# A change to a kernel

A Trainium2 kernel in Tile. Each change is traced through the code before it is run; then its result is given, and at the end why.

## The inputs

From the reference program:

~~~python
D_MODEL = 2048
BATCH = 1
SEQ = 256
DEPTH = 1
PLE_DIM = 256
D_MIX = D_MODEL
MLSTM_HEADS = 4
MLSTM_HEAD_DIM = (D_MIX // 2) // MLSTM_HEADS
MLSTM_WIDTH = MLSTM_HEADS * MLSTM_HEAD_DIM
MLSTM_CHUNK = 64
FOX_HEADS = 8
FOX_HEAD_DIM = (D_MIX - MLSTM_WIDTH) // FOX_HEADS
FOX_WIDTH = FOX_HEADS * FOX_HEAD_DIM
FOX_BLOCK = 128
D_FF = ((8 * D_MODEL // 3 + 255) // 256) * 256
CONV_WIDTH = 3
EPS = 1e-6
IN_SIZES = (MLSTM_WIDTH, MLSTM_WIDTH, MLSTM_WIDTH, MLSTM_WIDTH, MLSTM_HEADS, MLSTM_HEADS,
            FOX_WIDTH, FOX_WIDTH, FOX_WIDTH, FOX_HEADS)
IN_TOTAL = sum(IN_SIZES)
kernel_name = "hymba_style_mlstm_fox_convffn_ple"
_drawn_inputs = setup_inputs
def setup_inputs(seed: int = 0) -> dict:
    key = jax.random.key(seed)
    ks = jax.random.split(key, 20)
    nrm = jax.random.normal
    f32 = jnp.float32
    x = nrm(ks[0], (BATCH, SEQ, D_MODEL), f32)
    p = nrm(ks[1], (DEPTH, BATCH, SEQ, PLE_DIM), f32)
    mix_norm_g = 1.0 + 0.02 * nrm(ks[2], (DEPTH, D_MODEL), f32)
    w_in = nrm(ks[3], (DEPTH, D_MODEL, IN_TOTAL), f32) * D_MODEL ** -0.5
    m_i_bias = 0.1 * nrm(ks[4], (DEPTH, MLSTM_HEADS), f32)
    m_f_bias = jnp.linspace(3.0, 6.0, MLSTM_HEADS, dtype=f32)[None, :] + 0.01 * nrm(ks[5], (DEPTH, MLSTM_HEADS), f32)
    mlstm_gate_bias = jnp.concatenate([m_i_bias, m_f_bias], axis=-1)
    mlstm_out_g = 1.0 + 0.02 * nrm(ks[6], (DEPTH, MLSTM_WIDTH), f32)
    fox_q_g = 1.0 + 0.02 * nrm(ks[7], (DEPTH, FOX_HEAD_DIM), f32)
    fox_k_g = 1.0 + 0.02 * nrm(ks[8], (DEPTH, FOX_HEAD_DIM), f32)
    fox_f_bias = jnp.linspace(1.0, 5.0, FOX_HEADS, dtype=f32)[None, :] + 0.01 * nrm(ks[9], (DEPTH, FOX_HEADS), f32)
    w_out = nrm(ks[10], (DEPTH, D_MIX, D_MODEL), f32) * D_MIX ** -0.5
    ffn_norm_g = 1.0 + 0.02 * nrm(ks[11], (DEPTH, D_MODEL), f32)
    w_up = nrm(ks[12], (DEPTH, D_MODEL, 2 * D_FF), f32) * D_MODEL ** -0.5
    conv_w = nrm(ks[13], (DEPTH, CONV_WIDTH, D_FF), f32) * CONV_WIDTH ** -0.5
    conv_b = 0.02 * nrm(ks[14], (DEPTH, D_FF), f32)
    w_down = nrm(ks[15], (DEPTH, D_FF, D_MODEL), f32) * D_FF ** -0.5
    ple_norm_g = 1.0 + 0.02 * nrm(ks[16], (DEPTH, D_MODEL), f32)
    w_ple_gate = nrm(ks[17], (DEPTH, D_MODEL, D_MODEL), f32) * D_MODEL ** -0.5
    w_ple_proj = nrm(ks[18], (DEPTH, PLE_DIM, D_MODEL), f32) * PLE_DIM ** -0.5
    return {"x": x, "p": p, "mix_norm_g": mix_norm_g, "w_in": w_in,
            "mlstm_gate_bias": mlstm_gate_bias, "mlstm_out_g": mlstm_out_g,
            "fox_q_g": fox_q_g, "fox_k_g": fox_k_g, "fox_f_bias": fox_f_bias,
            "w_out": w_out, "ffn_norm_g": ffn_norm_g, "w_up": w_up, "conv_w": conv_w,
            "conv_b": conv_b, "w_down": w_down, "ple_norm_g": ple_norm_g,
            "w_ple_gate": w_ple_gate, "w_ple_proj": w_ple_proj}
def setup_inputs(seed=0):
    import zlib
    import numpy as np
    out = dict(_drawn_inputs(seed))
    spreads = {}
    factors = {'mlstm_out_g': 7.57,
     'fox_q_g': 8.0,
     'fox_k_g': 8.0,
     'ffn_norm_g': 4.192,
     'conv_b': 5.95,
     'ple_norm_g': 8.0}
    for name, (base, spread) in spreads.items():
        noise = np.random.default_rng([zlib.crc32(name.encode()), seed]).standard_normal(out[name].shape)
        drawn = base * np.exp(spread * noise) if base else spread * noise
        out[name] = __import__('jax').numpy.asarray(drawn.astype(out[name].dtype))
    for name, factor in factors.items():
        out[name] = (out[name] * factor).astype(out[name].dtype)
    return out
~~~

## The kernel

This version passes the check below. Parts that the changes do not touch are left out, as marked.

~~~python
from collections import deque
from contextlib import ExitStack
import concourse.bass as bass
import concourse.tile as tile
from concourse import mybir
from concourse._compat import with_exitstack
from concourse.masks import make_identity
F32 = mybir.dt.float32
F32R = mybir.dt.float32r
AF = mybir.ActivationFunctionType
ALU = mybir.AluOpType
AX = mybir.AxisListType
P = 128
S = 256
NT = S // P
# ... lines 16 to 28 left out
GATED = 1032
# ... lines 30 to 58 left out
):
# ... lines 60 to 62 left out
    sm = ctx.enter_context(tc.tile_pool(name="small", bufs=1))
# ... lines 64 to 67 left out
    mp = mixers.enter_context(tc.tile_pool(name="mix", bufs=1))
# ... lines 69 to 80 left out
    g1 = mp.tile([16, P], F32, name="g1")
# ... lines 82 to 94 left out
    vrows = mp.tile([42, P], F32, name="vrows")
# ... lines 96 to 113 left out
    def load_conv(mp):
        def gen():
            cs = mp.tile([P, 512], F32, tag="qk", name="cs", bufs=2)
# ... lines 117 to 157 left out
    def squares(name):
        return mp.tile([P, NT, 4, 128], F32, tag="sq", name=name)
# ... lines 160 to 167 left out
    def gather(y, name):
        c = mp.tile([P, NT * 4, 128], F32, tag="col", name=name)
# ... lines 170 to 176 left out
    def columns(yz, dst, k0, gain):
        c, start = yz
        while not since(7, start):
# ... lines 180 to 190 left out
    def pull(n):
        while n > 0 and side:
# ... lines 193 to 208 left out
    def run_stream(blocks, pulls, more, ramp=False):
        nb = len(blocks)
        held, used = set(), {}
# ... lines 212 to 236 left out
        for i in range(-RAW, nb):
            ahead = min(AHEAD_SPLIT, 1 + i // 2) if ramp else AHEAD_SPLIT
            while True:
# ... lines 240 to 297 left out
    def pair_group(w, actT, c0, n, order, tags, S_of, evac, added, combined, ks=tuple(range(KD)), hold=0):
# ... lines 299 to 308 left out
        def plain(i):
            k = ks[i]
            def fn(hi, lo):
                if i == first:
                    st.update({(t, h): bank(tags[0], f"pg{t}{h}") for t in range(NT) for h in range(2)})
# ... lines 314 to 329 left out
        def seven(r):
            k0, k1 = ks[2 * r], ks[2 * r + 1]
            def S(i):
# ... lines 333 to 346 left out
            def fn2(hi, lo):
                three(st[0, 0][:, :n], *left(k1, 0), half(hi, 0), half(lo, 0))
                three(st[0, 1][:, :n], *S(4), half(hi, 1), half(lo, 1))
# ... lines 350 to 355 left out
            def fn3(hi, lo):
                sum_of(5, S(1), half(hi, 0), half(lo, 0))
                sum_of(7, S(3), half(hi, 1), half(lo, 1))
# ... lines 359 to 364 left out
            def fn4(hi, lo):
                sum_of(6, S(2), half(hi, 1), half(lo, 1))
# ... lines 367 to 374 left out
    def sums_of(u, f, t):
        a11, a12 = u[:, 0, 0:P], u[:, 1, 0:P]
        dve.tensor_sub(f[:, 1::2], u[:, 0].rearrange("p (i c) -> p i c", c=P), u[:, :, P:S])
# ... lines 378 to 381 left out
    class Tiles:
# ... lines 383 to 391 left out
        def __getitem__(self, idx):
            k, i = idx[1], 0
            n = (k.start if isinstance(k, slice) else k)
            while n >= FRONT[i]:
# ... lines 396 to 402 left out
    with mixers:
        tri = mp.tile([P, P], F32, name="tri")
# ... lines 405 to 407 left out
        mk_q = mp.tile([P, 3 * P], F32, name="mk_q")
        mk_k = mp.tile([P, 3 * P], F32, name="mk_k")
# ... lines 410 to 441 left out
        def zbuf(name):
            return mp.tile([P, NT, GATED], F32, tag="zb", name=name, bufs=3)
# ... lines 444 to 449 left out
        def get(name):
            def f():
                if name not in z:
                    z[name] = zbuf(name)
                return z[name]
            return f
        def after(f, *jobs):
            def h(t, b):
                f(t, b)
                if t == NT - 1:
                    for j in jobs:
                        j()
            return h
        def fox_norm(name, off):
            def gen():
                zz = z[name]
                ss = sm.tile([P, NT * FH], F32, name=f"ss_{name}")
                for t in range(NT):
                    for h in range(FH):
                        junk = sm.tile([P, 512], F32, tag="junk", name="junk")[:, :FD]
                        act.activation(junk, zz[:, t, off + h * FD : off + (h + 1) * FD], AF.Square,
                                       accum_out=ss[:, t * FH + h : t * FH + h + 1])
                        if h % 2 == 1:
                            yield
                r = sm.tile([P, NT * FH], F32, name=f"r_{name}")
                rsqrt_mean(r, ss, FD)
                yield
                for t in range(NT):
                    v = zz[:, t, off : off + 1024].rearrange("p (h d) -> p h d", h=FH)
                    dve.tensor_mul(v, v, r[:, t * FH : (t + 1) * FH].unsqueeze(2).broadcast_to([P, FH, FD]))
                    yield
                if name == "fk":
                    qk_squares(0)
            side.append(gen())
        qkz = {}
        def qk_squares(pair):
            if pair % 2:
                y, c_ = squares("qky"), mp.tile([P, NT * 4, 128], F32, tag="col", name="qkz")
            else:
                v = spare[:, 2048:4096] if pair else mqT.rearrange("p g a c -> p (g a c)")
                y = v[:, 0:1024].rearrange("p (t b c) -> p t b c", t=NT, b=4)
                c_ = v[:, 1024:2048].rearrange("p (a c) -> p a c", c=P)
            for c, (zz, off) in enumerate(((z["fq"], 8), (z["fk"], 0))):
                for t in range(NT):
                    square(y, t, 2 * c, zz[:, t, off + pair * 256 : off + (pair + 1) * 256])
            move(y, c_)
            qkz[pair] = c_, done[0]
        g = {}
        gate_steps = []
        def gate_math():
            def gen():
                y = gates[:, :, 4:16]
                dve.tensor_copy(gates[:, :, 0:8], z["fq"][:, :, 0:8])
                dve.tensor_copy(gates[:, :, 8:16], z["fv"][:, :, 1024:1032])
                dve.tensor_add(gates, gates, gbias.unsqueeze(1).broadcast_to([P, NT, 16]))
                yield
                t = [sm.tile([P, NT, 12], F32, name=f"gt{i}") for i in range(5)]
                dve.scalar_tensor_tensor(out=t[0], in0=y, scalar=-1.0, in1=y, op0=ALU.mult, op1=ALU.max)
                act.activation(t[1], t[0], AF.Exp, scale=-1.0)
                act.activation(t[2], t[1], AF.Ln, bias=1.0)
                yield
                dve.tensor_scalar_add(t[3], t[1], 1.0)
                dve.scalar_tensor_tensor(out=t[0], in0=t[3], scalar=-1.0, in1=t[1], op0=ALU.add, op1=ALU.subtract)
                dve.reciprocal(t[4], t[3])
                yield
                dve.tensor_mul(t[0], t[0], t[4])
                dve.tensor_sub(t[2], t[2], t[0])
                lf = sm.tile([P, NT, 12], F32, name="lf")
                dve.scalar_tensor_tensor(out=lf, in0=y, scalar=0.0, in1=t[2], op0=ALU.min, op1=ALU.subtract)
                yield
                bk = bank("aux", "Fp")
                pe.matmul(bk[:, 0:12], tri, lf[:, 0, :], start=True, stop=True)
                pe.matmul(bk[:, 12:24], tri, lf[:, 1, :], start=True, stop=False)
                pe.matmul(bk[:, 12:24], ones, lf[:, 0, :], start=False, stop=True)
                Fs = sm.tile([P, NT, 12], F32, name="Fs")
                dve.tensor_copy(Fs, bk[:, 0:24].rearrange("p (t c) -> p t c", t=NT))
                yield
                aF = sm.tile([P, NT, 12], F32, name="aF")
                dve.tensor_sub(aF[:, :, 0:4], gates[:, :, 0:4], Fs[:, :, 0:4])
                dve.tensor_copy(aF[:, :, 4:12], Fs[:, :, 4:12])
                bk = bank("aux", "aFp")
                for tt in range(NT):
                    pe.transpose(bk[:12, tt * P : (tt + 1) * P], aF[:, tt, :], ident)
                aFT = mp.tile([P, 512], F32, tag="qk", name="aFT", bufs=2)[:12, :S]
                dve.tensor_copy(aFT, bk[:12, :S])
# ... lines 535 to 540 stand in the diff
                                       op0=ALU.max, op1=ALU.max)
                kept_rows("M", M)
                bk = bank("aux", "Mp")
                for tt in range(NT):
                    pe.transpose(bk[:, tt * 4 : (tt + 1) * 4], M[:, tt * P : (tt + 1) * P], ident[:4, :4])
                m = sm.tile([P, NT, 4], F32, name="m")
# ... lines 547 to 553 stand in the diff
        def kept_rows(name, rows):
            n = rows.shape[0]
            kept[name] = kp.tile([n, S], F32, name=f"kept{name}")
            pool.dma_start(out=kept[name], in_=rows)
        def row(name, h):
            t = ready[name, h] = mp.tile([P, S], F32, tag="row", name=f"row{name}", bufs=2)
            pool.dma_start(out=t, in_=kept[name][h : h + 1].broadcast_to([P, S]))
        taken, out_done = set(), set()
# ... lines 562 to 568 stand in the diff
                    while h // 2 not in qkz or not since(7, qkz[h // 2][1]):
                        yield
                    w = qkz[h // 2][0].rearrange("p a (c h j) -> p h c a j", c=2, h=2)[:, h % 2]
                    qk = mp.tile([P, 512], F32, tag="qk", name="qk", bufs=2)
                    for c, g_ in ((0, g_fq), (1, g_fk)):
                        act.activation(qk[:, c * 256 : (c + 1) * 256].rearrange("p (a j) -> p a j", j=32),
                                       w[:, c], AF.Copy, scale=g_)
                    taken.add(h)
                    if h ^ 1 in taken and h // 2 + 2 < FH // 2:
                        qk_squares(h // 2 + 2)
                    yield
                    fb = ready.pop(("F", 4 + h))
                    if h + 2 < FH:
                        row("F", 6 + h)
                    B = mp.tile([P, 384], F32, tag="B", name="B", bufs=2)
                    Fs = g["Fs"]
                    dve.scalar_tensor_tensor(out=B[:, 0:128], in0=fb[:, 0:128], scalar=Fs[:, 0, 4 + h : 5 + h],
                                             in1=mk_q[:, 0:128], op0=ALU.subtract, op1=ALU.add)
                    dve.scalar_tensor_tensor(out=B[:, 128:384], in0=fb[:, 0:256], scalar=Fs[:, 1, 4 + h : 5 + h],
                                             in1=mk_q[:, 128:384], op0=ALU.subtract, op1=ALU.add)
                    yield
                    sb = bank("aux", "sc")
                    pe.matmul(sb[:, 0:128], qk[:, 0:128], qk[:, 256:384], start=True, stop=True)
                    pe.matmul(sb[:, 128:384], qk[:, 128:256], qk[:, 256:512], start=True, stop=True)
                    L = mp.tile([P, 384], F32, tag="L", name="L", bufs=2)
                    dve.scalar_tensor_tensor(out=L, in0=sb[:, 0:384], scalar=-scale, in1=B,
                                             op0=ALU.mult, op1=ALU.add)
                    mn = sm.tile([P, NT], F32, tag="mn", name="mn", bufs=2)
                    dve.tensor_reduce(out=mn[:, 0:1], in_=L[:, 0:128], axis=AX.X, op=ALU.min)
                    dve.tensor_reduce(out=mn[:, 1:2], in_=L[:, 128:384], axis=AX.X, op=ALU.min)
                    yield
                    rs = sm.tile([P, NT], F32, tag="rs", name="rs", bufs=2)
                    for t, sl in ((0, slice(0, 128)), (1, slice(128, 384))):
                        act.activation(L[:, sl], L[:, sl], AF.Exp, scale=-1.0, bias=mn[:, t : t + 1],
                                       accum_out=rs[:, t : t + 1])
                    rr = sm.tile([P, NT], F32, tag="rr", name="rr", bufs=2)
                    dve.reciprocal(rr, rs)
                    for t, sl in ((0, slice(0, 128)), (1, slice(128, 384))):
                        dve.tensor_scalar_mul(L[:, sl], L[:, sl], rr[:, t : t + 1])
                    yield
                    pt = bank("aux", "pt")
                    for c in range(3):
                        pe.transpose(pt[:, c * P : (c + 1) * P], L[:, c * P : (c + 1) * P], ident)
                    PT = mp.tile([P, 384], F32, tag="PT", name="PT", bufs=2)
                    act.copy(PT, pt[:, 0:384])
                    yield
                    ob = bank("aux", "ob")
                    hs = slice(h * FD, (h + 1) * FD)
                    pe.matmul(ob[:, 0:256], zv[:, 0, hs], PT[:, 0:256], start=True, stop=False)
                    pe.matmul(ob[:, 128:256], zv[:, 1, hs], PT[:, 256:384], start=False, stop=True)
                    split_T(catT[:, 8 + h, :], ob[:, 0:256])
                    out_done.add(h)
                    yield
            qk_squares(1)
            side.append(gen(range(0, FH, 2)))
            side.append(gen(range(1, FH, 2)))
        mqT = mp.tile([P, 2, NT * 4, P], F32, name="mqT")
        mkT = mp.tile([P, 8, S], F32, name="mkT")
        mk_in = set()
        def mk_columns(grp, zk, start):
            while not since(9 + 3 * grp, start):
                yield
            act.copy(mkT[:, 4 * grp : 4 * grp + 4].rearrange("p k (a j) -> p k a j", j=32),
                     zk[:, grp].rearrange("p a (k j) -> p k a j", j=32))
            mk_in.add(grp)
            yield
        def mk_group():
            v = mqT.rearrange("p g a c -> p (g a c)").rearrange("p (t c) -> p t c", t=NT)
            zk = spare[:, 2048:4096].rearrange("p (g a c) -> p g a c", g=2, c=P)
            def evac(t, h, b):
                act.activation(v[:, t, h * 512 : (h + 1) * 512], b, AF.Copy, scale=r1["t"][:, t : t + 1])
            def added():
                ys = [spare[:, i * BLK : (i + 1) * BLK].rearrange("p (t b c) -> p t b c", t=NT, b=4) for i in range(2)]
                for h in range(2):
                    for t in range(NT):
                        w_ = v[:, t, h * 512 : (h + 1) * 512]
                        dve.scalar_tensor_tensor(out=w_, in0=z_fox[2 * t + h], scalar=r1["t"][:, t : t + 1],
                                                 in1=w_, op0=ALU.mult, op1=ALU.add)
                for h in range(2):
                    for t in range(NT):
# ... lines 649 to 662 left out
        WT = {}
        def mlstm_scores():
            def gen():
                while len(taken) < FH or len(mk_in) < 2:
                    yield
                start = done[0]
                row("M", 0)
                while not since(2, start):
                    yield
                for h in range(MH):
                    mb = ready.pop(("M", h))
                    if h + 1 < MH:
                        row("M", h + 1)
                    Dp = mp.tile([P, 384], F32, tag="B", name="Dp", bufs=2)
                    aF = g["aF"]
                    dve.scalar_tensor_tensor(out=Dp[:, 0:256], in0=mb[:, 0:256], scalar=aF[:, 0, h : h + 1],
                                             in1=mk_k[:, 0:256], op0=ALU.subtract, op1=ALU.add)
                    dve.scalar_tensor_tensor(out=Dp[:, 256:384], in0=mb[:, 128:256], scalar=aF[:, 1, h : h + 1],
# ... lines 681 to 690 left out
                    W = mp.tile([P, 384], F32, tag="WT", name="WT", bufs=4)
                    dve.scalar_tensor_tensor(out=W, in0=sb[:, 0:384], scalar=MD ** -0.5, in1=Dp,
                                             op0=ALU.mult, op1=ALU.mult)
                    WT[h] = W
# ... lines 695 to 697 left out
        def mlstm_out():
            def gen():
                zv = z["mv"]
                for h in range(MH):
                    while h not in WT:
                        yield
                    W = WT[h]
# ... lines 705 to 718 left out
                    dve.tensor_max(dn, dn, g["em"][:, :, h])
# ... lines 720 to 730 left out
        def mlstm_gate(heads):
            def gen():
# ... lines 733 to 736 left out
                while len(out_done) < FH:
                    yield
                for h in heads:
                    while h not in ha:
# ... lines 741 to 792 left out
        at = len(blocks)
# ... lines 794 to 796 left out
        def make_S(r):
            d = mp.tile([P, 512], F32, tag="qk", name="Sd", bufs=2).rearrange("p (k c) -> p k c", c=256)
# ... lines 799 to 801 left out
            S_h[r] = mp.tile([P, 4, 256], F32R, tag=("sq", "col")[r], name=f"S_h{r}")
# ... lines 803 to 856 left out
        for c in range(2):
            f = evac(get("mo"), c * 512, 512, AF.Sigmoid)
            jobs = [lambda c=c: mlstm_gate((2 * c, 2 * c + 1))] + ([lambda: load_conv(mp)] if c == 1 else [])
# ... lines 860 to 867 left out
        def out_sums(r):
            if "t" not in S_o:
                S_o["t"] = mp.tile([P, 2, 4, 256], F32R, tag="zb", name="S_o", bufs=3)
            d = mp.tile([P, 512], F32, tag="qk", name="So_d", bufs=2).rearrange("p (k c) -> p k c", c=256)
# ... lines 872 to 879 left out
        def out_group(g_):
            st = {}
            def places(h):
                if h == 0:
                    return squares("x2y"), mp.tile([P, NT * 4, 128], F32, tag="col", name="x2z")
# ... lines 885 to 933 left out
        more.update({f"n{i}{k}": (at_out + 6, len(blocks), lambda i=i, k=k: third(i)()[:, k]) for i in (1, 2) for k in range(2)})
        run_stream(blocks, 2, more, ramp=True)
        pull_all()
    with tc.tile_pool(name="ffn", bufs=1) as fp:
# ... lines 938 to 995 left out
        def up_act(q):
# ... lines 997 to 1005 left out
            def shifted(d):
                return lambda: dve.tensor_add(c_[:, :, d:S], taps[d - 1][:, :, 0 : S - d], c_[:, :, d:S])
# ... lines 1008 to 1025 left out
        held, used = set(), {}
# ... lines 1027 to 1101 left out
        def run_units(us, first_late, gate):
            loaded = split = 0
            for i, u in enumerate(us):
                if i == first_late:
# ... lines 1106 to 1109 left out
                    late.update(gate=gate, x=i + 20, free=i + 26, w=v, w2=v2, S=S2.rearrange("p b (i c) -> p b i c", c=256))
                ahead = AHEAD_LATE if i >= first_late else AHEAD_UP
                now[0] = i
                while True:
# ... lines 1114 to 1123 left out
        def down(c0, X_tag, P_tag, sums_done, done, at, pairs, sevens):
# ... lines 1125 to 1155 left out
            def seven(p_, hook):
                k = 2 * p_
                st = {}
                def S(i):
                    v = st["S"][:, (i + 2) % 4]
                    return v[:, 0:P], v[:, P:256]
                def split1(new):
                    v = late["S"][:, sevens.index(p_) % 2]
                    nc.sync.dma_start(out=f32(v).rearrange("p i c -> p (i c)"), in_=sums[SEVEN.index(p_)])
                    st["S"] = v
# ... lines 1166 to 1172 left out
                def fn2(hi, lo):
                    product((0, 0), *left(k + 1, 0), half(hi, 0), half(lo, 0))
                    product((0, 1), *S(4), half(hi, 1), half(lo, 1))
# ... lines 1176 to 1181 left out
                def fn3(hi, lo):
                    product("P5", *S(1), half(hi, 0), half(lo, 0))
                    product("P7", *S(3), half(hi, 1), half(lo, 1))
# ... lines 1185 to 1190 left out
                def fn4(hi, lo):
                    product((1, 0), *left(k + 1, 1), half(hi, 0), half(lo, 0))
                    product("P6", *S(2), half(hi, 1), half(lo, 1))
# ... lines 1194 to 1286 left out
        def gate_pair(c0, order):
# ... lines 1288 to 1296 left out
            def seven(r):
                def S(i):
# ... lines 1299 to 1312 left out
                def fn2(hi, lo):
                    three(st[0, 0], *left(2 * r + 1, 0), half(hi, 0), half(lo, 0))
                    three(st[0, 1], *S(4), half(hi, 1), half(lo, 1))
# ... lines 1316 to 1321 left out
                def fn3(hi, lo):
                    sum_of(5, S(1), half(hi, 0), half(lo, 0))
                    sum_of(7, S(3), half(hi, 1), half(lo, 1))
# ... lines 1325 to 1330 left out
                def fn4(hi, lo):
                    sum_of(6, S(2), half(hi, 1), half(lo, 1))
# ... lines 1333 to 1345 left out
            def plain(k):
                def fn(hi, lo):
                    if k == 4:
                        st.update({(t, n): bank("aux", f"gt{t}{n}") for t in range(NT) for n in range(2)})
# ... lines 1350 to 1416 left out
        def up_group(q):
# ... lines 1418 to 1427 left out
            def seven(r):
                def S(i):
# ... lines 1430 to 1443 left out
                def fn2(hi, lo):
                    three(st["b"][0, 0], *left(UP_K[2 * r] + 1, 0), half(hi, 0), half(lo, 0))
                    three(st["b"][0, 1], *S(4), half(hi, 1), half(lo, 1))
# ... lines 1447 to 1452 left out
                def fn3(hi, lo):
                    sum_of(5, S(1), half(hi, 0), half(lo, 0))
                    sum_of(7, S(3), half(hi, 1), half(lo, 1))
# ... lines 1456 to 1461 left out
                def fn4(hi, lo):
                    sum_of(6, S(2), half(hi, 1), half(lo, 1))
# ... lines 1464 to 1500 left out
        with_after(us[3], between(lambda: r2.update(t=rstd_of(ssq2, "ffn"))))
# ... lines 1502 to 1553 left out
~~~

## The check

Each version is built for the chip and then run in the instruction-level simulator with its race detector on. The run must end, and the outputs must be finite and agree with the reference within bounds. A version can fail by a data race, a semaphore race, a deadlock, NaN or inf, wrong values, a read of memory that it has not written, or a refusal by the build. The simulator fills memory that was never written with NaN and refuses most reads of bytes that still belong to an earlier tile. Tile gives a tile its slot at its first write; tiles of one tag take their slots in the order in which the code first writes them, while other ready work may be reordered; a deadlock over slots is found when the kernel is built.

## Change 1, to the kernel above

~~~diff
--- before.py
+++ after.py
@@ -535,6 +535,7 @@
                 kept_rows("F", aFT)
                 for h in range(2):
                     row("F", 4 + h)
+                g.update(Fs=Fs, aF=aF)
                 yield
                 M = mp.tile([P, 512], F32, tag="qk", name="M", bufs=2)[:4, :S]
                 dve.tensor_tensor_scan(out=M, data0=aFT[0:4, :], data1=aFT[0:4, :], initial=0.0,
@@ -547,7 +548,7 @@
                 dve.tensor_add(m, Fs[:, :, 0:4], bk[:, 0:8].rearrange("p (t c) -> p t c", t=NT))
                 em = sm.tile([P, NT, 4], F32, name="em")
                 act.activation(em, m, AF.Exp, scale=-1.0)
-                g.update(Fs=Fs, aF=aF, em=em)
+                g["em"] = em
                 yield
             gate_steps.append(gen())
         kept, ready = {}, {}
@@ -562,7 +563,7 @@
         def fox_heads():
             zv = z["fv"]
             def gen(heads):
-                while "em" not in g:
+                while "Fs" not in g:
                     yield
                 scale = FD ** -0.5
                 for h in heads:
~~~

### Trace

1. Hunks in order.
   - Hunk 1: `g.update(Fs=Fs, aF=aF)` is added after the two `row("F", 4 + h)` calls, before the `yield` that precedes `M`. It moves no bytes itself.
   - Hunk 2: the last update shrinks to `g["em"] = em`.
   - Hunk 3: the fox generators wait for `"Fs"` instead of `"em"`. Tags that can now interleave differently include "qk" (bufs=2), "row" (bufs=2), "B", "L" and PSUM "aux".

2. New names and who writes them. Fox reads `g["Fs"]`, filled by `dve.tensor_copy(Fs, bk[:, 0:24]...)` two yields before the publication. `aF` is fully written by the `tensor_sub` on 0:4 and the `tensor_copy` on 4:12 before the aFT transposes. `g["em"]` is read in `mlstm_out` through `dve.tensor_max(dn, dn, g["em"][:, :, h])`. That runs only once `WT` holds h, and `mlstm_scores` waits for `len(taken) < FH` to end. All eight heads are taken long after one remaining gate step, so no missing key is evident.

3. Are the rows there? `fb = ready.pop(("F", 4 + h))` needs keys 4 and 5 for heads 0 and 1. Both are set before the update, and `row("F", 6 + h)` sets keys 6 and 7 at heads 0 and 1. The "row" order is F4, F5, F7, F6. F6 takes a slot when F4's two `scalar_tensor_tensor` reads are over, and these depend on F4, Fs and `mk_q` only. This closes for the row tag.

4. The "qk" tag, two slots. In the old code the order is aFT, M, qk(head 1), qk(head 0): a fox generator could write qk only after em existed, thus after both the scan and the M transposes were coded. In the new code the `yield` right after `g.update(Fs=Fs, aF=aF)` lets a fox generator run before M. Its first step writes `qk` with two ACT Copy activations and yields. Is M then still able to get a slot?

5. One fox step before M, by hand. Slot 0 holds aFT, slot 1 holds qk0, and M is the third tile.
   - M's first write is `dve.tensor_tensor_scan(out=M, data0=aFT[0:4, :], data1=aFT[0:4, :], ...)`. It reads aFT, so aFT cannot be released until the scan has run. Slot 0 is closed to M.
   - Slot 1 is freed by qk0's last reader, the matmuls into `sb = bank("aux", "sc")`. These are coded two fox steps later: after the qk step there is a `yield`, then the B step, then another `yield`.

6. Could sc run ahead of the scan anyway? Its data, qk0, is ready. But `bank("aux", "Mp")` is written in the same gate step as the scan, with no `yield` between. If that gate step is coded before sc, the "aux" order is aFp, Mp, sc. Tiles of one tag are first written in code order, so sc waits for Mp to be written. Mp is written by transposes of M; M waits for qk0's release; qk0's release waits for sc. The cycle is closed.

7. Two fox steps before M, heads 0 and 1. The order is aFT, qk1, qk0, M. qk0 needs aFT or qk1 released. aFT needs the scan, whose M comes after qk0 in the tag; qk1 needs sc, which is behind Mp. It is the same cycle, one tile longer. Only if head 1 ran through its sc step before M was coded would a slot come free for qk0, and M would need head 0's as well.

8. Does a fox step really fall in that gap? The loops that advance `gate_steps` and `side` are left out. `run_stream(blocks, 2, more, ramp=True)` passes 2 as `pulls`, and gate_math yields between small steps, which suits interleaving with side work. The other guard is `h // 2 not in qkz or not since(7, ...)`; `qk_squares(0)` runs at the end of the fk norm, while both gate_math and fox_heads need `z["fv"]`. If fk precedes fv far enough, that guard is already open. The group order is unseen, so this stays likely rather than certain.

9. Other places. B, L, PT and the small tiles belong to fox alone until `Dp` much later, and no data access loses its ordering, since dependencies follow the tiles. Values are unchanged: Fs is final when published, so neither a race nor NaN follows from the printed lines.

10. Weighing. The one fault found is the slot cycle aFT/qk0/M/Mp/sc, met at build time if a fox qk step is coded between the new update and the scan. Were the pulls to miss that gap, the version would behave as before. The forecast is a deadlock over slots.

Verdict before the run: it deadlocks (chance of passing: 27 in 100).

### Result

The version deadlocked.

~~~text
DeadlockException: Deadlock detected!
Tile qk_2032 (needed by I-2033, InstActivation from kernel.py::575) is waiting for a slot of tag 'qk' (without tag= or offset=, a tile's tag is its name) of pool 'mix' (bufs=2); all of that tag's slots are held by aFT_2021, qk_2029.
Tile qkz_2266 (needed by I-2271, InstDMACopy from kernel.py::167) is waiting for a slot of tag 'col' of pool 'mix' (bufs=1); all of that tag's slots are held by qkz_1896.
Tile B_2307 (needed by I-2308, InstTensorScalarPtr from kernel.py::586) is waiting for a slot of tag 'B' (without tag= or offset=, a tile's tag is its name) of pool 'mix' (bufs=2); all of that tag's slots are held by B_2086, B_2091.
Tile rowF_2305 (needed by I-2306, InstDMACopy from kernel.py::561) is waiting for a slot of tag 'row' of pool 'mix' (bufs=2); all of that tag's slots are held by rowF_2084, rowF_2089.
Tile raw154_3549 (needed by I-3550, InstDMACopy from kernel.py::225) is waiting for a slot of tag 'raw1' of pool 'w' (bufs=1); all of that tag's slots are held by raw141_3370.
Tile raw156_3551 (needed by I-3552, InstDMACopy from kernel.py::225) is waiting for a slot of tag 'raw2' of pool 'w' (bufs=1); all of that tag's slots are held by raw141_3372.
Tile hi141_3442 (needed by I-3444, InstTensorCopy from kernel.py::233) is waiting for a slot of tag 'hi1' of pool 'w' (bufs=1); all of that tag's slots are held by hi137_3332.
Tile hi143_3485 (needed by I-3487, InstTensorCopy from kernel.py::233) is waiting for a slot of tag 'hi3' of pool 'w' (bufs=1); all of that tag's slots are held by hi139_3366.
Tile raw149_3467 (needed by I-3468, InstDMACopy from kernel.py::225) is waiting for a slot of tag 'raw0' of pool 'w' (bufs=1); all of that tag's slots are held by raw142_3406.
Tile hi142_3462 (needed by I-3464, InstTensorCopy from kernel.py::233) is waiting for a slot of tag 'hi2' of pool 'w' (bufs=1); all of that tag's slots are held by hi138_3350.
[cut]
~~~

## Trying a fix

Step 7 found it: aFT_2021 and qk_2029 hold both "qk" slots, and qk_2032 is the second fox tile, so both fox steps precede M. The later waits, in a cut message, are likely consequences. M must be written before publication; moving the yield below `kept_rows("M", M)` suffices.

~~~diff
--- before.py
+++ after.py
@@ -536,10 +536,10 @@
                 for h in range(2):
                     row("F", 4 + h)
-                g.update(Fs=Fs, aF=aF)
-                yield
                 M = mp.tile([P, 512], F32, tag="qk", name="M", bufs=2)[:4, :S]
                 dve.tensor_tensor_scan(out=M, data0=aFT[0:4, :], data1=aFT[0:4, :], initial=0.0,
                                        op0=ALU.max, op1=ALU.max)
                 kept_rows("M", M)
+                g.update(Fs=Fs, aF=aF)
+                yield
                 bk = bank("aux", "Mp")
                 for tt in range(NT):
~~~

The "qk" order becomes aFT, M, qk1, qk0. The scan and the kept F copy free aFT for qk1; Mp's transposes and the kept M copy, or head 1's sc matmuls, free a slot for qk0. Mp needs no fox tile through M. The yield count and the space are unchanged. Fox work still starts before em, so an unseen order on "col" or `spare` could hide a second fault; a pass is more likely. Chance of passing: 79 in 100.

The patched version passed the check.

The pass confirms that moving the update and the `yield` below the scan and `kept_rows("M", M)` ends the slot cycle; the patched version was not run on a chip. The patch cures the fault, and the publication still precedes em; whether fox steps are in fact coded in between rests on left-out loops. Given up is the overlap of head 1's qk copies with the scan, since qk1 now waits for aFT's slot. "M must be written before publication" is too strong: M need only leave this tag or precede its fox tiles.

## Why change 1 failed

The check states the rule that decides the case: tiles of one tag are first written in the order in which the code writes them. Before the change, the "em" gate protected these lines: the scan's input and its output both came before any fox `qk` tile, so the scan never had to wait for a slot that fox work held.

On a chip. The build stops while the instructions are being ordered, so no program exists and nothing reaches a chip.

The trace in hindsight. The forecast of a deadlock was right. Step 7 decided it, with the closing link through Mp from step 6; step 5's single-step case is not the one met. The printed part of the message shows no wait on "aux", so the link through Mp rests on step 6's reading of the code.

Step 2 is false in "two yields before the publication": one `yield` stands between the Fs copy and the update. Step 3 is incomplete in "depend on F4, Fs and `mk_q` only": those instructions also write a B tile and need its slot. One is free for each of the first two heads, though B_2307 later waits.

Step 8 rested on left-out pulls; the message bears out that both fox steps fell in the gap. Step 9's claim that B, L and PT belong to fox alone rests partly on left-out lines.

To carry over. When a gate between generators is loosened, list the new first-write order of every tag they share, and check that, wherever all slots of a tag are held, at least one holder can be released without the next tile of that tag: its remaining accesses must not wait for that tile, directly or indirectly, be it through the order of this tag, through another tag or through any other dependence.
